# A change to a kernel

A Trainium2 kernel in raw Bass. Each change is traced through the code before it is run; then its result is given, and at the end why.

## The inputs

From the reference program:

~~~python
D_MODEL = 1024
BATCH = 1
SEQ = 512
DEPTH = 2
DEC_BATCH = 1
DEC_SEQ = 512
PAST_LEN = 128
GRID_W = 64
EPS = 1e-6
MLA_HEADS = 8
QK_NOPE = 64
QK_ROPE = 32
V_DIM = 64
Q_LORA = 256
KV_LORA = 256
ROPE_THETA = 10000.0
ATTN_BLOCK = 128
MLA_WIDTH = MLA_HEADS * V_DIM
NA_HEADS = 8
NA_DIM = 64
NA_WIN_H = 8
NA_WIN_W = 16
NA_WIDTH = NA_HEADS * NA_DIM
MIX0_WIDTH = MLA_WIDTH + NA_WIDTH
IN0_SIZES = (Q_LORA, KV_LORA, QK_ROPE, NA_WIDTH, NA_WIDTH, NA_WIDTH, MIX0_WIDTH)
IN0_WIDTH = sum(IN0_SIZES)
ML_HEADS = 4
ML_INNER = 2 * D_MODEL
ML_DIM = ML_INNER // ML_HEADS
ML_CONV = 5
QKV_BLOCK = 4
QKV_NB = ML_INNER // QKV_BLOCK
ML_CHUNK = 128
N_EVEN = (DEPTH + 1) // 2
N_ODD = DEPTH // 2
kernel_name = 'hybrid_mla_natten_mlstm_encoder'
~~~

The reference program's inputs, by name, type and shape:

~~~text
x_prompt: float32 [1, 512, 1024]
x_sample: float32 [1, 512, 1024]
c_prompt: float32 [1, 1024]
c_sample: float32 [1, 1024]
g_norm: float32 [2, 1024]
w_ada: float32 [2, 1024, 3072]
b_ada: float32 [2, 3072]
g_final: float32 [1024]
w_in0: float32 [1, 1024, 3104]
g_qlat: float32 [1, 256]
g_kvlat: float32 [1, 256]
w_uq: float32 [1, 256, 768]
w_ukv: float32 [1, 256, 1024]
na_rpb: float32 [1, 8, 15, 31]
w_out0: float32 [1, 1024, 1024]
w_in1: float32 [1, 1024, 4096]
conv_w: float32 [1, 5, 2048]
conv_b: float32 [1, 2048]
w_q: float32 [1, 512, 4, 4]
w_k: float32 [1, 512, 4, 4]
w_v: float32 [1, 512, 4, 4]
w_gate: float32 [1, 6144, 16]
b_gate: float32 [1, 16]
g_mh: float32 [1, 2048]
skip: float32 [1, 2048]
w_out1: float32 [1, 2048, 1024]
~~~

## The kernel

This version passes the check below. Parts that the changes do not touch are left out, as marked.

~~~python
import concourse.bass as bass
from concourse import mybir
F32 = mybir.dt.float32
F32R = mybir.dt.float32r
ALU = mybir.AluOpType
ACT = mybir.ActivationFunctionType
AX = mybir.AxisListType
P = 128
D = 1024
T = 512
G = 2
DC = D // P
TM = T // P
EPS = 1e-6
LAT = 256
HEADS = 8
# ... lines 17 to 19 left out
GRID_W = 64
ROWS = T // GRID_W
WIN_W = 16
INNER = 2048
IC = INNER // P
ML_H = 4
HC = IC // ML_H
ML_D = INNER // ML_H
TAPS = 5
NEG = -1e30
RPB_R, RPB_C = 15, 31
PADW = 128
BANDS = 14
VA = dict(c=(0, 16), gn=(16, 32), bada=(32, 80), gfin=(80, 88), gq=(88, 90), gkv=(90, 92), convb=(92, 108))
VB = dict(convw=(0, 80), gmh=(80, 96), skip=(96, 112))
CONST = {}
_at = 0
for _n, _w in (("ident", P), ("perm", P), ("ones", P), ("cos", T), ("sin", T), ("dmf", P), ("dmb", P),
               ("sel", 8 * P), ("band", GRID_W), ("blk", 32), ("mf", 1), ("mb", 1), ("eps", 1), ("one", 1), ("mhalf", 1)):
    CONST[_n] = (_at, _at + _w)
    _at += _w
CONST_W = _at
B_LAT, B_NAQK, B_NAV, B_KR = 0, 4, 12, 16
B_GATE, B_OUT0 = 17, 25
B_XM, B_Z, B_OUT1 = 33, 49, 65
B_END = 81
SLOTS = 3
# ... lines 47 to 52 stand in the diff
        if name not in sems:
            sems[name] = nc.alloc_semaphore(name)
        return sems[name]
    free = [0]
    nc.alloc_sbuf_tensor("arena", [P, 53200], F32)
    arena_at = nc.sbuf_base - 4 * 53200
    def take(n, at=None):
        lo = free[0] if at is None else at
        if at is None:
            free[0] += (n + 7) // 8 * 8
        assert lo + n <= 53200, (lo, n)
        return nc.alloc_sbuf_tensor_at(f"at_{lo}_{n}", [P, n], F32, offset=arena_at + 4 * lo)[:, :]
    def chunks(ap, w):
        return ap.rearrange("p (c w) -> p c w", w=w)
    def take_r(name, n, at=None):
        lo = free[0] if at is None else at
# ... lines 69 to 72 left out
    const = take(CONST_W)
    def cst(name, rows=P):
        a, b = CONST[name]
        return const[0:rows, a:b]
    ident = cst("ident")
# ... lines 78 to 81 left out
    rsg = take(TM)
    modg = take(2 * 24).rearrange("p (l c) -> p l c", l=2)
    sclg = take(2 * DC).rearrange("p (l c) -> p l c", l=2)
    bif = take(2)
    Gt = chunks(take(IC * P), P)
# ... lines 87 to 99 stand in the diff
        free[0] = LAYER
    at_layer()
    rowsA, rowsB = take(P), take(P)
    siluc = take(DC * G)
    padt = take(PADW)
    rpbt = take(32)
    Araw = take(3 * 64).rearrange("p (w c i) -> p w c i", w=3, i=4)
    X = take(3 * IC * P).rearrange("p (w c m) -> p w c m", w=3, m=P)
    wg = chunks(take(3 * IC * 16), 16)
# ... lines 109 to 113 left out
    PROLOGUE_END = free[0]
# ... lines 115 to 129 left out
    k_lo = free[0]
# ... lines 131 to 134 left out
    rinv = take(64)
    q_lo = free[0]
    qcat = chunks(take(8 * T), T)
    otok = chunks(take(4 * D), D)
# ... lines 139 to 146 stand in the diff
    dg = take(T, at=q_lo)
    navT = chunks(take(2 * T, at=n_lo + 3 * 4 * T + 8 * T), T)
    lnl = chunks(take(2 * T, at=q_lo + 4 * T), T)
    lrs = chunks(take(2 * T, at=q_lo + 6 * T), T)
    qpe = chunks(take(2 * T, at=o_lo + 6 * T), T)
    def pair(name, hi_at, lo_at, n=DC):
        return (chunks(take_r(name + "_hi", n * T, at=hi_at), T), chunks(take_r(name + "_lo", n * T, at=lo_at), T))
    h_A = pair("h_a", k_lo, o_lo)
    h_D = pair("h_d", n_lo, n_lo + DC * T)
    o_D = pair("o_d", n_lo + 2 * DC * T, q_lo)
    assert n_lo + 3 * DC * T <= q_lo
    at_layer()
# ... lines 159 to 190 stand in the diff
        return PS[n][:, :]
    def va(name, n=0):
        return vecA[:, VA[name][0] + n:VA[name][0] + n + 1]
    def vb(name, n=0):
        return vecB[:, VB[name][0] + n:VB[name][0] + n + 1]
    def w_src(b):
        def cut(w, lo, n=P):
            return w[:, lo:lo + n].rearrange("(k p) n -> p k n", p=P)
# ... lines 199 to 218 left out
    def act_split_first(act, b):
        act.wait_ge(sem("w_first"), 16 * SLOTS)
        act.activation(whi[:, b], wring[:, b], ACT.Copy).then_inc(sem("w_hi_first"), 1)
    def dve_split_first(dve, b):
        dve.wait_ge(sem("w_hi_first"), b + 1)
        dve.tensor_tensor(wlo[:, b], wring[:, b], whi[:, b].bitcast(F32), ALU.subtract).then_inc(sem("w_lo_first"), 1)
    def wait_split(pe, b):
        if b < PAIRS:
            pe.wait_ge(sem("w_lo_first"), PAIRS)
        else:
            pe.wait_ge(sem("w_lo"), b + 1 - PAIRS)
    def act_split(act, b):
        if b >= B_END:
            return
        if b < SLOTS:
            act.wait_ge(sem("w_first"), 16 * SLOTS)
        else:
            act.wait_ge(sem(f"w_in{b % SLOTS}"), 16 * (b // SLOTS))
        act.wait_ge(sem("blk_done"), b - PAIRS + 1)
        act.activation(whi[:, b % PAIRS], wring[:, b % SLOTS], ACT.Copy).then_inc(sem("w_hi"), 1)
# ... lines 239 to 243 left out
            .then_inc(sem("w_lo"), 1)
    ADA = 2 * DC
    with nc.Block() as block:
# ... lines 247 to 255 left out
                sp.dma_start(xin[:, m], xs[0, m * P:(m + 1) * P, :]).then_inc(sem("x_in"), 16)
# ... lines 257 to 263 left out
        def _(pool):
# ... lines 265 to 274 left out
            lo = GRID_W - WIN_W
# ... lines 276 to 290 left out
            pool.tensor_tensor(flat, flat, cst("mhalf").to_broadcast([P, TM * G]), ALU.pow).then_inc(sem("p_rsx"), 1)
        @block.vector
        def _(dve):
# ... lines 294 to 299 left out
            def mod_columns(dve, l):
                dve.wait_ge(sem("p_modT"), l + 1)
                lo = VA["bada"][0] + 24 * l
# ... lines 303 to 332 left out
            lo = VA["gn"][0]
# ... lines 334 to 345 left out
            act.wait_ge(sem("x_in"), 16 * TM)
# ... lines 347 to 357 left out
        def _(pe):
            def ada(l, between=None):
# ... lines 360 to 362 left out
                for k in range(DC):
                    b = DC * l + k
                    pe.wait_ge(sem(f"p_w{b % 4}"), 16 * (b // 4 + 1))
                    for n in range(6):
                        lo = 32 * (n % 4)
# ... lines 368 to 387 left out
            def ada_T(l):
                pe.wait_ge(sem("p_modrow"), 6 * (l + 1))
                for c in range(3 * DC):
                    at = G * c
# ... lines 392 to 403 left out
    def stream_weights(sp, consumed_to):
        while streamed[0] < min(consumed_to + PAIRS + SLOTS, B_END):
            b = streamed[0]
            if b - SLOTS >= PAIRS:
                sp.wait_ge(sem("w_lo"), b - SLOTS + 1 - PAIRS)
            sp.dma_start(wring[:, b % SLOTS], w_src(b)).then_inc(sem(f"w_in{b % SLOTS}"), 16)
            streamed[0] += 1
    def three(pe, o, stationary, moving, first, final):
        pe.matmul(o, stationary[0], moving[0], start=first, stop=False)
        pe.matmul(o, stationary[0], moving[1], start=False, stop=False)
        return pe.matmul(o, stationary[1], moving[0], start=False, stop=final)
# ... lines 415 to 418 left out
                pool.tensor_copy(acc, sqb[:, 0]).then_inc(sem("sq_added"), 1)
            else:
                pool.wait_ge(sem("sq_added"), (DC - 1) * (n - 1) + c)
                pool.tensor_tensor(acc, acc, sqb[:, c % 2], ALU.add).then_inc(sem("sq_added"), 1)
    def pe_mean_square(pe, n, bank, sqb):
        pe.wait_ge(sem("sq_added"), (DC - 1) * n)
        pe.matmul(ps(bank), cst("ones"), acc, start=True, stop=False)
        pe.wait_ge(sem("sq_done"), DC * n)
        pe.matmul(ps(bank), cst("ones"), sqb[:, (DC - 1) % 2], start=False, stop=True).then_inc(sem("ms_full"), 1)
    def act_rstd(act, n, bank, ln_t):
        act.activation(warm, cst("one"), ACT.Ln).then_inc(sem("warm"), 1)
        act.wait_ge(sem("ms_full"), n)
        act.activation(ln_t, ps(bank), ACT.Ln, bias=cst("eps"), scale=1.0 / D).then_inc(sem("ln_done"), 1)
        act.wait_ge(sem("ln_done"), n)
        act.activation(rstd, ln_t, ACT.Exp, scale=-0.5).then_inc(sem("rstd_done"), 1)
# ... lines 434 to 444 left out
                dve.wait_ge(sem("h_hi"), DC * n + k + 1)
# ... lines 446 to 449 left out
    def act_h(act, n, l, h, which=range(DC)):
        for c in which:
            act.wait_ge(sem("h_scaled"), DC * n + c + 1)
            act.activation(h[0][:, c], htmp[:, c % 2], ACT.Identity, bias=modg[:, l, c:c + 1]).then_inc(sem("h_hi"), 1)
# ... lines 454 to 463 left out
                last.then_inc(sem("blk_done"), 1)
# ... lines 465 to 469 left out
        last.then_inc(sem("blk_done"), 1)
# ... lines 471 to 475 left out
    with nc.Fori(0, G) as g:
        with nc.Block() as block:
            @block.sync
            def _(sp):
                stream_weights(sp, 3)
                for k in range(2):
                    for dst, w, a, e in ((uq[:, k, 0:512], w_uq, 0, NOPE), (uq[:, k, 512:768], w_uq, NOPE, QK),
                                         (ukv[:, k, 0:512], w_ukv, 0, NOPE), (ukv[:, k, 512:1024], w_ukv, NOPE, NOPE + VD)):
                        src = w[k * P:(k + 1) * P, :].rearrange("p (h d) -> p h d", h=HEADS)[:, :, a:e]
# ... lines 485 to 488 left out
                pe.wait_ge(sem("x_in"), 16 * TM)
# ... lines 490 to 492 left out
                        pe.matmul(ps(4), cst("ones"), dg, start=True, stop=True).then_inc(sem("rs_full"), 1)
# ... lines 494 to 514 left out
                                last = pe.matmul(ps(5 + n), cst("ones"), lsq[:, 2 * n + c], start=(c == 0), stop=(c == 1))
# ... lines 516 to 527 left out
            def evacuate(copy, b):
                src = ps(b % 4)
# ... lines 530 to 573 left out
                    dve.wait_ge(sem("blk_done"), b + 1)
# ... lines 575 to 601 left out
                            act.activation(lnl[:, n], ps(5 + n), ACT.Ln, bias=cst("eps"), scale=1.0 / LAT)\
# ... lines 603 to 606 left out
                    act.wait_ge(sem("blk_done"), b + 1)
# ... lines 608 to 613 left out
        with nc.Block() as block:
# ... lines 615 to 630 left out
            def _(dve):
# ... lines 632 to 639 left out
                for h in range(HEADS):
                    k, lo = h // 4, 32 * (h % 4)
# ... lines 642 to 661 left out
                sp.sem_clear(sem("x_in"))
# ... lines 663 to 698 left out
        UN = 2 * HEADS * TM
        with nc.Block() as block:
            SB = (0, 1, 6, 7)
            LT, LV = 2, 4
            @block.sync
            def _(sp):
                for h in range(HEADS):
                    if h >= 2:
                        sp.wait_ge(sem("c_bias"), TM * (h - 1))
                    for rr in range(2):
                        src = bass.AP(tensor=rpb_pad.tensor, offset=h * RPB_R * PADW + (1 - rr) * PADW,
# ... lines 710 to 756 left out
            def _(dve):
                for i in range(UN + LV):
                    if i < UN:
                        u, m = divmod(i, TM)
                        dve.wait_ge(sem("c_s"), i + 1)
                        src = ps(SB[i % 4])
                        if u >= HEADS:
# ... lines 764 to 770 left out
                            bias = T2[:, h % 2].rearrange("p (e k) -> p e k", k=GRID_W)[:, e:e + ROWS, ::-1]
# ... lines 772 to 774 left out
                            src = sb[:, i % 2]
# ... lines 776 to 786 left out
            def _(act):
                for i in range(UN + LT):
                    if i < UN:
# ... lines 790 to 792 left out
                        src = ps(SB[i % 4]) if i < UN // 2 else sb[:, i % 2]
                        act.activation(Pt[:, i % 3], src, ACT.Exp, bias=nmx[:, i:i + 1],
                                       accum_out=rsum[:, i:i + 1]).then_inc(sem("c_exp"), 1)
# ... lines 796 to 815 left out
                        last.then_inc(sem("blk_done"), 1)
# ... lines 817 to 819 left out
                pe.wait_ge(sem("sq_added"), (DC - 1) * n)
# ... lines 821 to 823 left out
                        last = pe.matmul(ps(0)[:, m:m + 1], part[:, m * P:(m + 1) * P], cst("ones")[:, 0:1],
                                         start=(k == 0), stop=(k == 1))
# ... lines 826 to 830 left out
                    dve.wait_ge(sem("blk_done"), b0 + kblocks * (j + 1))
# ... lines 832 to 839 left out
                        act.wait_ge(sem("sq_added"), (DC - 1) * (n - 1) + j - 1)
# ... lines 841 to 845 left out
        with nc.Block() as block:
# ... lines 847 to 869 left out
                    act.wait_ge(sem("blk_done"), B_GATE + c + 1)
# ... lines 871 to 876 left out
            def _(dve):
                dve_h(dve, 1, 0, h_D)
                for c in range(DC):
# ... lines 880 to 882 left out
                    dve.tensor_tensor(otmp[:, c % 2], ps(c % 2), sg0[:, c % 2], ALU.mult).then_inc(sem("d_tmp"), 1)
# ... lines 884 to 888 left out
        E_BANK, GATE_BANK = 4, 7
# ... lines 890 to 899 left out
        def act_up(act):
            act_rstd(act, 1, 0, lnv1)
            act_h(act, 2, 1, h_E)
            for c in range(IC + 1):
                if c < IC:
                    act.wait_ge(sem("blk_done"), B_XM + c + 1)
                    act.activation(xm[:, c], ps(E_BANK + c % 3), ACT.Copy).then_inc(sem("e_xm"), 1)
                    act_split(act, B_XM + c + PAIRS)
                if c >= 1:
                    act.wait_ge(sem("e_conv"), TAPS * c)
                    act.activation(xc[:, c - 1], yconv[:, (c - 1) % 2], ACT.Silu, bias=va("convb", c - 1))\
                        .then_inc(sem("e_xc"), 1)
        def dve_up(dve):
            dve.wait_ge(sem("rstd_done"), 2)
            dve_h(dve, 2, 1, h_E)
            for c in range(IC):
                src, y = ps(E_BANK + c % 3), yconv[:, c % 2]
                dve_split(dve, B_XM + c + PAIRS)
                dve.wait_ge(sem("e_xm"), c + 1)
                if c >= 2:
                    dve.wait_ge(sem("e_xc"), c - 1)
                dve.tensor_scalar(y, src, vb("convw", 2 * IC + c), None, ALU.mult).then_inc(sem("e_conv"), 1)
                for n, t in enumerate((0, 1, 3, 4)):
                    d = t - 2
                    lo, hi = max(0, -d), T - max(0, d)
# ... lines 925 to 931 stand in the diff
                last = pe.matmul(ps(GATE_BANK)[0:40], Weff[:, 2 * c + a], src[:, c],
# ... lines 933 to 954 stand in the diff
                ins.then_inc(sem("f_dve"), 1)
                dve.wait_ge(sem("f_dve"), n[0])
            def blend(o, fwd, bwd):
                link(dve.tensor_scalar(o, fwd, cst("mf", 8), None, ALU.mult))
                link(dve.scalar_tensor_tensor(o, bwd, cst("mb", 8), o, ALU.mult, ALU.add))
            dve.memset(gOnes, 1.0)
            dve.wait_ge(sem("f_pre"), 1)
            link(dve.tensor_scalar(gF, ps(GATE_BANK)[32:40], bif[0:8, 1:2], None, ALU.add))
            dve.scalar_tensor_tensor(gE, gF, -1.0, gF, ALU.mult, ALU.max).then_inc(sem("f_abs"), 1)
            dve.tensor_scalar(gI, ps(GATE_BANK)[0:8], bif[0:8, 0:1], None, ALU.add).then_inc(sem("f_gI"), 1)
# ... lines 965 to 1143 stand in the diff
                def link(ins):
# ... lines 1145 to 1211 stand in the diff
            @block.sync
            def _(sp):
                stream_weights(sp, B_END)
                sp.wait_ge(sem("blk_done"), B_OUT1)
                for m in range(TM):
                    sp.dma_start(xin[:, m], xs[G - 1, m * P:(m + 1) * P, :]).then_inc(sem("x_in"), 16)
                sp.wait_ge(sem("w_lo"), B_END - PAIRS)
# ... lines 1219 to 1234 left out
            def _(act):
                act_h(act, 3, 1, h_E)
                for c in range(IC):
                    act.wait_ge(sem("blk_done"), B_Z + c + 1)
                    act.activation(sg1[:, c % 2], ps(1 + c % 3), ACT.Silu).then_inc(sem("h_sg"), 1)
                    act_split(act, B_Z + c + PAIRS)
                    act.wait_ge(sem("h_tmp"), c + 1)
                    act.activation(u_H[0][:, c], utmp[:, c % 2], ACT.Copy).then_inc(sem("h_uhi"), 1)
                h_act(act)
            @block.vector
            def _(dve):
                dve_h(dve, 3, 1, h_E)
                for c in range(IC):
# ... lines 1248 to 1254 stand in the diff
                        .then_inc(sem("h_u"), 1)
                h_dve(dve)
        with nc.Block() as block:
            def bank(n):
                return ps(1 + n % 7)
            @block.scalar
            def _(act):
                act.activation(warm, cst("one"), ACT.Ln).then_inc(sem("warm"), 1)
                act.wait_ge(sem("ms_full"), 2)
                act.activation(lnv1[:, 0:TM], ps(0)[:, 0:TM], ACT.Ln, bias=cst("eps"), scale=1.0 / D)\
                    .then_inc(sem("i_ln"), 1)
                act.wait_ge(sem("i_ln"), 1)
                act.activation(yrs, lnv1[:, 0:TM], ACT.Exp, scale=-0.5).then_inc(sem("i_rs"), 1)
# ... lines 1268 to 1301 left out
                sp.wait_ge(sem("x_in"), 16 * TM)
# ... lines 1303 to 1305 left out
def constants():
# ... lines 1307 to 1326 left out
    sel = np.zeros((8, 8, P))
# ... lines 1328 to 1331 left out
    lo = np.clip(col - WIN_W // 2, 0, GRID_W - WIN_W)
# ... lines 1333 to 1369 left out
~~~

## The check

Each version is built for the chip and then run in the instruction-level simulator with its race detector on. The run must end, and the outputs must be finite and agree with the reference within bounds. A version can fail by a data race, a semaphore race, a deadlock, NaN or inf, wrong values, a read of memory that it has not written, or a refusal by the build. The simulator fills memory that was never written with NaN and refuses most reads of bytes that still belong to an earlier tile.

## Change 1, to the kernel above

~~~diff
--- before.py
+++ after.py
@@ -47,6 +47,7 @@
 PAIRS = 2
 def trunk(nc, xs, vec_srcs, w_ada, w_in0, w_uq, w_ukv, rpb, w_out0, w_in1, w_q, w_k, w_v, w_gate, b_gate,
           w_out1, const_in, out):
+    a_rows = nc.dram_tensor("a_rows", (2 * ML_H, T), F32, kind="Internal").ap()
     rpb_pad = nc.dram_tensor("rpb_pad", (HEADS * RPB_R, PADW), F32, kind="Internal").ap()
     sems = {}
     def sem(name):
@@ -87,13 +88,16 @@
     BDv = chunks(take(IC * P), P)
     Weff = chunks(take(2 * IC * 40), 40)
     xT = chunks(take(DC * T), T)
+    htmp_lo = free[0]
     htmp = chunks(take(2 * T), T)
     rstd = take(T)
     yrs = take(TM)
     warm = take(1)
     whi = take_r("w_hi", PAIRS * DC * P).rearrange("p (s k n) -> p s k n", s=PAIRS, k=DC)
     wlo = take_r("w_lo", PAIRS * DC * P).rearrange("p (s k n) -> p s k n", s=PAIRS, k=DC)
+    ring_lo = free[0]
     wring = take(SLOTS * DC * P).rearrange("p (s k n) -> p s k n", s=SLOTS, k=DC)
+    acc_lo = free[0]
     acc = take(T)
     LAYER = free[0]
     def at_layer():
@@ -139,8 +143,8 @@
     sg0 = chunks(take(2 * T, at=LAYER), T)
     otmp = chunks(take(2 * T, at=LAYER + 2 * T), T)
     o_lo = q_lo + 8 * T
-    xin = chunks(take(4 * D, at=o_lo), D)
-    assert PROLOGUE_END <= o_lo
+    xin = chunks(take(4 * D, at=53200 - 4 * D), D)
+    assert PROLOGUE_END <= 53200 - 4 * D
     t0 = chunks(take(3 * T, at=o_lo), T)
     t1 = chunks(take(3 * T, at=o_lo + 3 * T), T)
     lsq = chunks(take(4 * T, at=q_lo), T)
@@ -159,32 +163,32 @@
     xm = chunks(take(IC * T), T)
     xc = chunks(take(IC * T), T)
     L1 = free[0]
+    h_E = pair("h_e", L1, L1 + DC * T)
+    free[0] = L1 + 2 * DC * T
+    yconv = chunks(take(2 * T, at=free[0]), T)
     sq1 = chunks(take(2 * T), T)
+    sg1 = chunks(take(2 * T), T)
     lnv1 = take(T)
-    utmp = chunks(take(2 * T), T)
-    yconv = chunks(take(2 * T), T)
-    sg1 = chunks(take(2 * T), T)
-    h_E = pair("h_e", free[0], free[0] + DC * T)
+    utmp = htmp
     u_H = pair("u_h", LAYER, LAYER + IC * T, n=IC)
-    assert free[0] + 2 * DC * T <= 53200
-    free[0] = L1
-    Vt = chunks(take(4 * T), T)
-    kk = chunks(take(4 * T), T)
-    Pd = take(2 * 1280)
-    Dm = chunks(take(4 * T), T)
-    Mm = chunks(take(2 * T), T)
-    nf = take(T)
-    hs = chunks(take(4 * T), T)
-    denr = take(T)
-    mrow = take(T)
+    Vs = pair("v_g", L1, L1 + 4 * T, n=4)
+    kks = pair("kk_g", L1 + 8 * T, L1 + 12 * T, n=4)
+    pts = pair("pt_g", L1 + 8 * T, L1 + 12 * T, n=4)
+    Pn = chunks(take(4 * T, at=L1 + 16 * T), T)
+    gA = take(T, at=L1 + 20 * T)[0:8, :]
+    xcs = pair("xc_g", L1 + 21 * T, L1 + 25 * T, n=4)
+    assert L1 + 29 * T <= 53200
+    Dm = chunks(take(4 * T, at=ring_lo), T)
+    Am = chunks(take(2 * T, at=ring_lo + 4 * T), T)
+    Abc = chunks(take(2 * T, at=htmp_lo), T)
+    g_rows = [take(T, at=L1 + (16 + n) * T) for n in range(4)] + [take(T, at=ring_lo + n * T) for n in range(2)]
+    free[0] = acc_lo
     cols = take(64).rearrange("p (m k r) -> p m k r", m=4, k=2)
-    den = take(8)
+    den = chunks(take(8), 2)
     bnst = take(4 * 6)
     mv = take(8).rearrange("p (m k) -> p m k", k=2)
-    hrs = take(4)
-    hln = take(4)
-    free[0] = L1
-    g_rows = [take(T, at=L1 + T * (8 + n)) for n in range(14)]
+    hrs = take(8)
+    hln = take(8)
     yst = chunks(take(4 * D, at=LAYER), D)
     PS = [nc.alloc_psum_tensor(f"ps{n}", [P, T], F32) for n in range(8)]
     def ps(n):
@@ -925,7 +929,7 @@
                     dve.wait_ge(sem("e_conv"), TAPS * c + n + 1)
                     dve.scalar_tensor_tensor(y[:, lo:hi], src[:, lo + d:hi + d], vb("convw", t * IC + c),
                                              y[:, lo:hi], ALU.mult, ALU.add).then_inc(sem("e_conv"), 1)
-        (gI, gF, gE, gL, gLF, gOnes, gBf, gBr, gB, gA, gMf, gMr, gBM, gFl) = [r[0:8, :] for r in g_rows]
+        gI, gF, gE, gB, gR, gOnes = [r[0:8, :] for r in g_rows]
         def pe_gates(pe, c):
             pe.wait_ge(sem("e_xc"), c + 1)
             for a, src in ((0, xc), (1, xm)):
@@ -933,22 +937,15 @@
                                  start=(c == 0 and a == 0), stop=(c == IC - 1 and a == 1))
             if c == IC - 1:
                 last.then_inc(sem("f_pre"), 1)
-        def pe_gate_columns(pe):
-            pe.wait_ge(sem("f_fl"), 1)
-            for m in range(TM):
-                pe.transpose(ps(3)[:, 16 * m:16 * m + 8], gA[:, m * P:(m + 1) * P], ident[0:8, 0:8])
-                last = pe.transpose(ps(3)[:, 16 * m + 8:16 * m + 16], gFl[:, m * P:(m + 1) * P], ident[0:8, 0:8])
-            last.then_inc(sem("f_cols"), 1)
-            pe.wait_ge(sem("f_colc"), 1)
         def act_gates(act):
             act.wait_ge(sem("f_abs"), 1)
             act.activation(gE, gE, ACT.Exp, scale=-1.0).then_inc(sem("f_act"), 1)
             act.wait_ge(sem("f_act"), 1)
-            act.activation(gL, gE, ACT.Ln, bias=cst("one", 8)).then_inc(sem("f_act"), 1)
+            act.activation(gE, gE, ACT.Ln, bias=cst("one", 8)).then_inc(sem("f_act"), 1)
         def act_floor(act):
             act.wait_ge(sem("f_bm"), 1)
-            act.activation(gFl, gBM, ACT.Exp, scale=-1.0).then_inc(sem("f_fl"), 1)
-        def dve_gates(dve, meanwhile):
+            act.activation(gE, gE, ACT.Exp, scale=-1.0).then_inc(sem("f_fl"), 1)
+        def dve_gates(dve, meanwhile, then):
             n = [0]
             def link(ins):
                 n[0] += 1
@@ -965,179 +962,232 @@
             meanwhile()
             dve.wait_ge(sem("f_gI"), 1)
             dve.wait_ge(sem("f_act"), 2)
-            link(dve.scalar_tensor_tensor(gLF, gF, 0.0, gL, ALU.min, ALU.subtract))
-            dve.tensor_tensor_scan(gBf, gOnes, gLF, 0.0, ALU.mult, ALU.add)
-            link(dve.tensor_tensor_scan(gBr[:, ::-1], gOnes, gLF[:, ::-1], 0.0, ALU.mult, ALU.add))
-            blend(gB, gBf, gBr)
+            link(dve.scalar_tensor_tensor(gF, gF, 0.0, gE, ALU.min, ALU.subtract))
+            dve.tensor_tensor_scan(gB, gOnes, gF, 0.0, ALU.mult, ALU.add)
+            link(dve.tensor_tensor_scan(gR[:, ::-1], gOnes, gF[:, ::-1], 0.0, ALU.mult, ALU.add))
+            blend(gB, gB, gR)
             link(dve.tensor_tensor(gA, gI, gB, ALU.subtract))
-            dve.tensor_tensor_scan(gMf, gOnes, gA, 0.0, ALU.mult, ALU.max)
-            link(dve.tensor_tensor_scan(gMr[:, ::-1], gOnes, gA[:, ::-1], 0.0, ALU.mult, ALU.max))
-            blend(mrow[0:8, :], gMf, gMr)
-            dve.tensor_tensor(gBM, gB, mrow[0:8, :], ALU.add).then_inc(sem("f_bm"), 1)
+            dve.sem_inc(sem("f_a"), 1)
+            dve.tensor_tensor_scan(gI, gOnes, gA, 0.0, ALU.mult, ALU.max)
+            link(dve.tensor_tensor_scan(gR[:, ::-1], gOnes, gA[:, ::-1], 0.0, ALU.mult, ALU.max))
+            blend(gI, gI, gR)
+            dve.tensor_tensor(gE, gB, gI, ALU.add).then_inc(sem("f_bm"), 1)
+            then()
             dve.wait_ge(sem("f_cols"), 1)
-            dve.tensor_copy(cols.rearrange("p m k r -> p (m k r)"), ps(3)[:, 0:64]).then_inc(sem("f_colc"), 1)
-        OFF = ((0, 512, 896, 1152), (0, 128, 384, 768))
-        def span(d, j):
-            return (j * P, T) if d == 0 else (0, (j + 1) * P)
-        def Pw(d, j):
-            lo, hi = span(d, j)
-            return Pd[:, 1280 * d + OFF[d][j]:1280 * d + OFF[d][j] + hi - lo]
+            src = ps(4)[:, 0:64].rearrange("p (m k r) -> p m k r", m=4, k=2)
+            dve.tensor_scalar(cols[:, :, 0], src[:, :, 0], -1.0, None, ALU.mult).then_inc(sem("f_colc"), 1)
+            dve.tensor_copy(cols[:, :, 1], src[:, :, 1]).then_inc(sem("f_colc"), 1)
+        def reach(d, i):
+            return (0, (i + 1) * P) if d == 0 else (i * P, T)
         with nc.Block() as block:
             @block.sync
             def _(sp):
-                stream_weights(sp, B_Z)
+                stream_weights(sp, B_Z - SLOTS)
+                sp.wait_ge(sem("f_a"), 1)
+                sp.dma_start(a_rows, gA).then_inc(sem("g_ar"), 16)
+                sp.wait_ge(sem("g_ar"), 16)
+                for h in range(ML_H):
+                    if h == 0:
+                        sp.wait_ge(sem("e_xc"), IC)
+                    else:
+                        sp.wait_ge(sem("g_D"), 14 * h)
+                        sp.wait_ge(sem("g_Am"), 2 * h)
+                    for d in range(2):
+                        r = 4 * d + h
+                        sp.dma_start(Abc[:, d], a_rows[r:r + 1, :].to_broadcast([P, T])).then_inc(sem("g_ab"), 16)
             @block.gpsimd
             def _(pool):
+                def split_x(h, c):
+                    n = h * HC + c
+                    pool.wait_ge(sem("e_xc"), n + 1)
+                    if h == 0 and c == 0:
+                        pool.wait_ge(sem("h_hi"), 3 * DC)
+                    if h > 0:
+                        pool.wait_ge(sem("g_s"), 4 * h)
+                    pool.tensor_copy(xcs[0][:, c], xc[:, n]).then_inc(sem("g_xh"), 1)
+                    pool.wait_ge(sem("g_xh"), n + 1)
+                    pool.tensor_tensor(xcs[1][:, c], xc[:, n], xcs[0][:, c].bitcast(F32), ALU.subtract)\
+                        .then_inc(sem("g_xs"), 1)
+                def masked(h):
+                    pool.wait_ge(sem("g_ab"), 32 * (h + 1))
+                    if h > 0:
+                        pool.wait_ge(sem("g_D"), 14 * h)
+                    else:
+                        pool.wait_ge(sem("w_lo"), B_Z)
+                    for d in range(2):
+                        mask = cst("dmf" if d else "dmb").unsqueeze(1).to_broadcast([P, TM, P])
+                        pool.tensor_tensor(chunks(Am[:, d], P), chunks(Abc[:, d], P), mask, ALU.subtract)\
+                            .then_inc(sem("g_Am"), 1)
+                def norm_factors(h, m):
+                    n = 4 * h + m
+                    pool.wait_ge(sem("g_mv"), n + 1)
+                    pool.tensor_scalar(hln[:, m:m + 1], mv[:, m, 1:2], cst("eps"), None, ALU.add).then_inc(sem("g_ln"), 1)
+                    pool.wait_ge(sem("g_ln"), n + 1)
+                    pool.tensor_tensor(hrs[:, m:m + 1], hln[:, m:m + 1], cst("mhalf"), ALU.pow).then_inc(sem("g_rp"), 1)
+                    pool.wait_ge(sem("g_rp"), n + 1)
+                    pool.tensor_scalar(hrs[:, 4 + m:5 + m], mv[:, m, 0:1], hrs[:, m:m + 1], -1.0, ALU.mult, ALU.mult)\
+                        .then_inc(sem("g_rs"), 1)
+                for c in range(HC):
+                    split_x(0, c)
+                masked(0)
+                for c in range(HC):
+                    split_x(1, c)
+                masked(1)
                 for h in range(ML_H):
-                    pool.wait_ge(sem("g_s"), 4 * h + 4)
+                    for c in range(HC):
+                        if h + 2 < ML_H:
+                            split_x(h + 2, c)
+                        norm_factors(h, c)
                     for c in range(HC):
                         n = h * HC + c
+                        pool.wait_ge(sem("g_kf"), n + 1)
                         pool.tensor_scalar(xc[:, n], xc[:, n], vb("skip", n), None, ALU.mult)\
                             .then_inc(sem("g_skx"), 1)
-                    pool.wait_ge(sem("g_mv"), 4 * h + 4)
-                    pool.tensor_scalar(hln, mv[:, :, 1], cst("eps"), None, ALU.add).then_inc(sem("g_ln"), 1)
-                    pool.wait_ge(sem("g_ln"), h + 1)
-                    pool.tensor_tensor(hrs, hln, cst("mhalf").to_broadcast([P, TM]), ALU.pow).then_inc(sem("g_rs"), 1)
+                    if h + 2 < ML_H:
+                        masked(h + 2)
             @block.tensor
             def _(pe):
-                def prep(h):
-                    for n in range(8):
-                        if h == 0 and n == 4:
-                            pe_gates(pe, IC - 2)
-                            pe_gates(pe, IC - 1)
-                        if h == 0 and n >= 2:
-                            if n - 2 < 4:
-                                pe.wait_ge(sem("g_v"), n - 1)
-                            else:
-                                pe.wait_ge(sem("g_kk"), n - 5)
-                        if h > 0:
-                            if n < 2:
-                                if h >= 2:
-                                    pe.wait_ge(sem("g_u"), HC * (h - 2) + 3 + n)
-                                else:
-                                    pe.wait_ge(sem("g_kk"), 3 + n)
-                            elif n < 6:
-                                pe.wait_ge(sem("g_v"), 4 * h + n - 1)
-                            else:
-                                pe.wait_ge(sem("g_kk"), 4 * h + n - 5)
-                        o = ps(n % 2)
-                        if n < 4:
-                            for c in range(HC):
-                                last = pe.matmul(o[:, c * P:(c + 1) * P], xm[:, h * HC + c, n * P:(n + 1) * P],
-                                                 BDv[:, h * HC + c], start=True, stop=True)
-                            last.then_inc(sem("g_vf"), 1)
+                def keys(h):
+                    for c in range(HC):
+                        n = h * HC + c
+                        if h == 1:
+                            pe.wait_ge(sem("f_gI"), 1)
+                        elif h > 1:
+                            pe.wait_ge(sem("g_hn"), 4 * (h - 2) + c + 1)
+                        pe.wait_ge(sem("e_xc"), n + 1)
+                        pe.matmul(ps(c + (4 if h else 0)), Gt[:, n], xc[:, n], start=True, stop=True)\
+                            .then_inc(sem("g_kf"), 1)
+                def token_values(h):
+                    for n in range(TM):
+                        if h == 0:
+                            pe.wait_ge(sem("g_kk"), n + 1)
+                        elif h + 1 < ML_H:
+                            pe.wait_ge(sem("g_kk"), 4 * (h + 1) + n + 1)
                         else:
-                            c = h * HC + n - 4
-                            pe.matmul(o, Gt[:, c], xc[:, c], start=True, stop=True).then_inc(sem("g_kf"), 1)
-                def maxima(h):
-                    for d in range(2):
-                        if h > 0:
-                            pe.wait_ge(sem("g_D"), 14 * h)
-                            pe.wait_ge(sem("g_den"), h)
-                        r = 4 * d + h
-                        lo = CONST["sel"][0] + r * P
-                        last = pe.matmul(ps(2 + d), const[0:8, lo:lo + P], mrow[0:8, :], start=True, stop=True)
-                    last.then_inc(sem("g_mf"), 1)
+                            pe.wait_ge(sem("g_hn"), 4 * (h - 1) + n + 1)
+                        o = ps(n + (4 if h else 0))
+                        for c in range(HC):
+                            last = pe.matmul(o[:, c * P:(c + 1) * P], xm[:, h * HC + c, n * P:(n + 1) * P],
+                                             BDv[:, h * HC + c], start=True, stop=True)
+                        last.then_inc(sem("g_vf"), 1)
                 def scores(h):
-                    for j in range(TM):
-                        if j == 0:
-                            pe.wait_ge(sem("g_kk"), 4 * h + 4)
-                        if h == 0 and j == TM - 1:
-                            pe.wait_ge(sem("f_gI"), 1)
-                        if h > 0:
-                            pe.wait_ge(sem("g_hs"), 4 * (h - 1) + (3 if j < 2 else 4))
+                    pe.wait_ge(sem("g_kk"), 4 * h + 4)
+                    pe.wait_ge(sem("g_xs"), 4 * h + 4)
+                    for i in range(TM):
+                        if h == 0:
+                            pe.wait_ge(sem("g_v"), i + 1)
+                        else:
+                            pe.wait_ge(sem("g_P"), 8 * (h - 1) + 2 * (i + 1))
                         for c in range(HC):
-                            last = pe.matmul(ps(4 + j), kk[:, c, j * P:(j + 1) * P], xc[:, h * HC + c],
-                                             start=(c == 0), stop=(c == HC - 1))
+                            last = three(pe, ps(i), (xcs[0][:, c, i * P:(i + 1) * P], xcs[1][:, c, i * P:(i + 1) * P]),
+                                         (kks[0][:, c], kks[1][:, c]), c == 0, c == HC - 1)
                         last.then_inc(sem("g_s"), 1)
+                def gate_columns():
+                    pe.wait_ge(sem("f_fl"), 1)
+                    pe.wait_ge(sem("g_kk"), 4 + 1)
+                    for m in range(TM):
+                        pe.transpose(ps(4)[:, 16 * m:16 * m + 8], gI[:, m * P:(m + 1) * P], ident[0:8, 0:8])
+                        last = pe.transpose(ps(4)[:, 16 * m + 8:16 * m + 16], gE[:, m * P:(m + 1) * P], ident[0:8, 0:8])
+                    last.then_inc(sem("f_cols"), 1)
+                def turn(h):
+                    pe.wait_ge(sem("g_Pn"), 4 * h + 4)
+                    for s in range(TM):
+                        if h == 0:
+                            pe.wait_ge(sem("g_kk"), 4 + s + 1)
+                            pe.wait_ge(sem("f_colc"), 2)
+                        else:
+                            pe.wait_ge(sem("g_u"), 4 * (h - 1) + s + 1)
+                        for i in range(TM):
+                            last = pe.transpose(ps(4 + s)[:, i * P:(i + 1) * P], Pn[:, i, s * P:(s + 1) * P], ident)
+                        last.then_inc(sem("g_t"), 1)
                 def values(h):
-                    pe.wait_ge(sem("g_P"), 8 * h + 8)
                     pe.wait_ge(sem("g_v"), 4 * h + 4)
-                    def weighted(d, m, o, rhs):
-                        js = range(0, m + 1) if d == 0 else range(m, TM)
-                        for j in js:
-                            lo = m * P - span(d, j)[0]
-                            last = pe.matmul(o, Pw(d, j)[:, lo:lo + P], rhs(j), start=(j == js[0]), stop=(j == js[-1]))
-                        return last
-                    for n in range(TM):
-                        for d in range(2):
-                            j = n if d == 0 else TM - 1 - n
-                            lo, hi = span(d, j)
-                            last = pe.matmul(ps(2 + d)[32 * d:32 * d + 1, lo:hi], cst("ones")[:, 0:1], Pw(d, j),
-                                             start=(n == 0), stop=(n == TM - 1))
-                    last.then_inc(sem("g_denr"), 1)
+                    pe.wait_ge(sem("g_pt"), 4 * h + 4)
                     for m in range(TM):
-                        if m >= 2:
-                            pe.wait_ge(sem("g_hs"), 4 * h + m - 1)
-                        for d in range(2):
-                            last = weighted(d, m, ps(4 + 2 * (m % 2) + d), lambda j: Vt[:, j])
+                        for s in range(TM):
+                            last = three(pe, ps(4 + m), (pts[0][:, s, m * P:(m + 1) * P], pts[1][:, s, m * P:(m + 1) * P]),
+                                         (Vs[0][:, s], Vs[1][:, s]), s == 0, s == TM - 1)
                         last.then_inc(sem("g_num"), 1)
-                        if m == 0:
-                            pe.wait_ge(sem("g_denc"), 2 * h + 2)
-                            for d in range(2):
-                                for k in range(TM):
-                                    last = pe.transpose(ps(2 + d)[:, k:k + 1], denr[32 * d:32 * d + 1, k * P:(k + 1) * P],
-                                                        cst("ones")[32 * d:32 * d + 1, 0:1])
-                            last.then_inc(sem("g_denf"), 1)
                 def back(h):
                     pe.wait_ge(sem("g_hn"), 4 * h + 4)
                     for c in range(HC):
-                        n = h * HC + c
-                        if c < 2:
-                            pe.wait_ge(sem("g_kk"), 4 * min(h + 2, ML_H) - 1 + c)
-                        else:
-                            pe.wait_ge(sem("g_u"), n - 1)
+                        if h + 1 < ML_H:
+                            pe.wait_ge(sem("g_v"), 4 * (h + 1) + c + 1)
                         for m in range(TM):
-                            last = pe.transpose(ps(c % 2)[:, m * P:(m + 1) * P], hs[:, m, c * P:(c + 1) * P], ident)
+                            last = pe.transpose(ps(4 + c)[:, m * P:(m + 1) * P],
+                                                xm[:, h * HC + m, c * P:(c + 1) * P], ident)
                         last.then_inc(sem("g_tr"), 1)
                 pe_up(pe)
-                prep(0)
+                keys(0)
+                token_values(0)
+                pe_gates(pe, IC - 2)
+                pe_gates(pe, IC - 1)
+                scores(0)
+                keys(1)
+                gate_columns()
                 for h in range(ML_H):
-                    scores(h)
-                    if h == 0:
-                        pe_gate_columns(pe)
-                        maxima(0)
+                    if h + 1 < ML_H:
+                        scores(h + 1)
+                    turn(h)
                     values(h)
+                    if h + 2 < ML_H:
+                        keys(h + 2)
                     if h + 1 < ML_H:
-                        prep(h + 1)
-                        maxima(h + 1)
+                        token_values(h + 1)
                     back(h)
             @block.scalar
             def _(act):
-                def copy_v(h):
-                    for m in range(4):
-                        act.wait_ge(sem("g_vf"), 4 * h + m + 1)
-                        if h > 0 and m == 0:
-                            act.wait_ge(sem("g_num"), 4 * h)
-                        act.activation(Vt[:, m], ps(m % 2), ACT.Copy).then_inc(sem("g_v"), 1)
+                def hi_keys(h):
+                    for c in range(HC):
+                        act.wait_ge(sem("g_kf"), 4 * h + c + 1)
+                        if h == 0 and c == 0:
+                            act.wait_ge(sem("blk_done"), B_Z)
+                        if h == 1 and c == 0:
+                            act.wait_ge(sem("g_s"), 4)
+                        act.activation(kks[0][:, c], ps(c + (4 if h else 0)), ACT.Copy).then_inc(sem("g_kh"), 1)
+                def hi_values(h):
+                    for n in range(TM):
+                        act.wait_ge(sem("g_vf"), 4 * h + n + 1)
+                        act.activation(Vs[0][:, n], ps(n + (4 if h else 0)), ACT.Copy).then_inc(sem("g_vh"), 1)
+                def decay(h, i):
+                    if i == 0:
+                        act.wait_ge(sem("g_Am"), 2 * h + 2)
+                    if h == 0 and i == 0:
+                        act.wait_ge(sem("f_colc"), 2)
+                    if 4 * h + i >= 2:
+                        act.wait_ge(sem("g_Pn"), 4 * h + i - 1)
+                    for d in range(2):
+                        a = cols[:, i, 0, 4 * d + h:4 * d + h + 1]
+                        sl = Dm[:, 2 * (i % 2) + d]
+                        act.activation(sl[:, i * P:(i + 1) * P], Am[:, d, i * P:(i + 1) * P], ACT.Exp, bias=a)\
+                            .then_inc(sem("g_D"), 1)
+                        lo, hi = (0, i * P) if d == 0 else ((i + 1) * P, T)
+                        if hi > lo:
+                            act.activation(sl[:, lo:hi], Abc[:, d, lo:hi], ACT.Exp, bias=a).then_inc(sem("g_D"), 1)
+                def normalise(h, m):
+                    act.wait_ge(sem("g_rs"), 4 * h + m + 1)
+                    act.activation(xm[:, h * HC + m], ps(4 + m), ACT.Identity, bias=hrs[:, 4 + m:5 + m],
+                                   scale=hrs[:, m:m + 1]).then_inc(sem("g_hn"), 1)
                 act_up(act)
-                copy_v(0)
+                hi_keys(0)
                 act_gates(act)
+                hi_values(0)
                 act_floor(act)
+                hi_keys(1)
+                for i in range(TM):
+                    decay(0, i)
                 for h in range(ML_H):
-                    act.wait_ge(sem("g_mf"), h + 1)
-                    act.wait_ge(sem("g_Mm"), 2 * h + 2)
-                    for j in range(TM):
-                        if j >= 2 or h > 0:
-                            act.wait_ge(sem("g_P"), 8 * h + 2 * (j - 1))
-                        for d in range(2):
-                            lo, hi = span(d, j)
-                            a = cols[:, j, 0, 4 * d + h:4 * d + h + 1]
-                            sl = Dm[:, 2 * (j % 2) + d]
-                            act.activation(sl[:, j * P:(j + 1) * P], Mm[:, d, j * P:(j + 1) * P], ACT.Exp, bias=a,
-                                           scale=-1.0).then_inc(sem("g_D"), 1)
-                            lo, hi = (lo + P, hi) if d == 0 else (lo, hi - P)
-                            if hi > lo:
-                                act.activation(sl[:, lo:hi], ps(2 + d)[:, lo:hi], ACT.Exp, bias=a, scale=-1.0)\
-                                    .then_inc(sem("g_D"), 1)
-                    act.wait_ge(sem("g_den"), h + 1)
-                    for m in range(TM):
-                        act.wait_ge(sem("g_num"), 4 * h + m + 1)
-                        if m or h:
-                            act.wait_ge(sem("g_hs"), 4 * h + m)
-                        act.activation(nf, ps(4 + 2 * (m % 2)), ACT.Copy, scale=den[:, m:m + 1]).then_inc(sem("g_nf"), 1)
+                    for s in range(TM):
+                        act.wait_ge(sem("g_t"), 4 * h + s + 1)
+                        act.activation(pts[0][:, s], ps(4 + s), ACT.Copy).then_inc(sem("g_ph"), 1)
+                    for i in range(TM):
+                        if h + 1 < ML_H:
+                            decay(h + 1, i)
+                        normalise(h, i)
+                    if h + 2 < ML_H:
+                        hi_keys(h + 2)
                     if h + 1 < ML_H:
-                        copy_v(h + 1)
+                        hi_values(h + 1)
             @block.vector
             def _(dve):
                 dves = [0]
@@ -1145,67 +1195,70 @@
                     dves[0] += 1
                     ins.then_inc(sem("g_dve"), 1)
                     dve.wait_ge(sem("g_dve"), dves[0])
-                def copy_k(h):
-                    if h == 0:
-                        dve.wait_ge(sem("e_xc"), IC)
+                def lo_keys(h):
                     for c in range(HC):
-                        dve.wait_ge(sem("g_kf"), 4 * h + c + 1)
-                        dve.tensor_copy(kk[:, c], ps(c % 2)).then_inc(sem("g_kk"), 1)
-                def maxima(h):
-                    dve.wait_ge(sem("g_mf"), h + 1)
+                        dve.wait_ge(sem("g_kh"), 4 * h + c + 1)
+                        dve.tensor_tensor(kks[1][:, c], ps(c + (4 if h else 0)), kks[0][:, c].bitcast(F32), ALU.subtract)\
+                            .then_inc(sem("g_kk"), 1)
+                def lo_values(h):
+                    for n in range(TM):
+                        dve.wait_ge(sem("g_vh"), 4 * h + n + 1)
+                        dve.tensor_tensor(Vs[1][:, n], ps(n + (4 if h else 0)), Vs[0][:, n].bitcast(F32), ALU.subtract)\
+                            .then_inc(sem("g_v"), 1)
+                def weights(h, i):
+                    n = 4 * h + i
+                    dve.wait_ge(sem("g_s"), n + 1)
+                    dve.wait_ge(sem("g_D"), 14 * h + (3, 7, 11, 14)[i])
+                    sl = [Dm[:, 2 * (i % 2) + d] for d in range(2)]
                     for d in range(2):
-                        mask = cst("dmb" if d else "dmf").unsqueeze(1).to_broadcast([P, TM, P])
-                        dve.tensor_tensor(chunks(Mm[:, d], P), chunks(ps(2 + d), P), mask, ALU.add)\
-                            .then_inc(sem("g_Mm"), 1)
+                        lo, hi = reach(d, i)
+                        dve.scalar_tensor_tensor(sl[d][:, lo:hi], ps(i)[:, lo:hi], ML_D ** -0.5, sl[d][:, lo:hi],
+                                                 ALU.mult, ALU.mult, accum_out=den[:, i, d:d + 1]).then_inc(sem("g_P"), 1)
+                    dve.wait_ge(sem("g_P"), 2 * n + 2)
+                    floor = cols[:, i, 1].rearrange("p (d r) -> p d r", d=2)[:, :, h]
+                    r = den[:, i]
+                    t = hln[:, 4:6]
+                    link(dve.scalar_tensor_tensor(t, r, -1.0, floor, ALU.mult, ALU.max))
+                    link(dve.tensor_tensor(r, r, t, ALU.max))
+                    link(dve.reciprocal(r, r))
+                    if h > 0 and i == 0:
+                        dve.wait_ge(sem("g_t"), 4 * h)
+                    lo, hi = i * P, (i + 1) * P
+                    ins = dve.tensor_scalar(Pn[:, i, 0:hi], sl[0][:, 0:hi], r[:, 0:1], None, ALU.mult)
+                    if hi < T:
+                        dve.tensor_scalar(Pn[:, i, hi:T], sl[1][:, hi:T], r[:, 1:2], None, ALU.mult)
+                    link(ins)
+                    dve.scalar_tensor_tensor(Pn[:, i, lo:hi], sl[1][:, lo:hi], r[:, 1:2], Pn[:, i, lo:hi],
+                                             ALU.mult, ALU.add).then_inc(sem("g_Pn"), 1)
+                def stats(h, m):
+                    dve.wait_ge(sem("g_num"), 4 * h + m + 1)
+                    link(dve.bn_stats(bnst[:, 6 * m:6 * m + 6], ps(4 + m)))
+                    if h > 0:
+                        dve.wait_ge(sem("g_rs"), 4 * (h - 1) + m + 1)
+                    dve.bn_aggr(mv[:, m], bnst[:, 6 * m:6 * m + 6]).then_inc(sem("g_mv"), 1)
                 dve_up(dve)
-                dve_gates(dve, lambda: copy_k(0))
-                maxima(0)
+                lo_keys(0)
+                dve_gates(dve, lambda: lo_values(0), lambda: lo_keys(1))
+                for i in range(TM):
+                    weights(0, i)
                 for h in range(ML_H):
-                    nD = 14 * h
-                    for j in range(TM):
-                        dve.wait_ge(sem("g_s"), 4 * h + j + 1)
-                        nD += 3 if j in (0, TM - 1) else 4
-                        dve.wait_ge(sem("g_D"), nD)
-                        for d in range(2):
-                            lo, hi = span(d, j)
-                            dve.scalar_tensor_tensor(Pw(d, j), ps(4 + j)[:, lo:hi], ML_D ** -0.5,
-                                                     Dm[:, 2 * (j % 2) + d, lo:hi], ALU.mult, ALU.mult)\
-                                .then_inc(sem("g_P"), 1)
-                    dve.wait_ge(sem("g_denr"), h + 1)
-                    for d in range(2):
-                        dve.tensor_copy(denr[32 * d:32 * d + 1, :], ps(2 + d)[32 * d:32 * d + 1]).then_inc(sem("g_denc"), 1)
-                    dve.wait_ge(sem("g_denf"), h + 1)
-                    if h:
-                        dve.wait_ge(sem("g_nf"), 4 * h)
-                    for d in range(2):
-                        dd = den[:, TM * d:TM * d + TM]
-                        link(dve.scalar_tensor_tensor(dd, ps(2 + d)[:, 0:TM], -1.0, cols[:, :, 1, 4 * d + h],
-                                                      ALU.mult, ALU.max))
-                        link(dve.tensor_tensor(dd, ps(2 + d)[:, 0:TM], dd, ALU.max))
-                    dve.reciprocal(den, den).then_inc(sem("g_den"), 1)
-                    dve.wait_ge(sem("g_den"), h + 1)
-                    for m in range(TM):
-                        dve.wait_ge(sem("g_nf"), 4 * h + m + 1)
-                        if h > 0 and m == 0:
-                            dve.wait_ge(sem("g_tr"), 4 * h)
-                        dve.scalar_tensor_tensor(hs[:, m], ps(4 + 2 * (m % 2) + 1), den[:, 4 + m:5 + m], nf,
-                                                 ALU.mult, ALU.add).then_inc(sem("g_hs"), 1)
-                        dve.wait_ge(sem("g_hs"), 4 * h + m + 1)
-                        link(dve.bn_stats(bnst[:, 6 * m:6 * m + 6], hs[:, m]))
-                        dve.bn_aggr(mv[:, m], bnst[:, 6 * m:6 * m + 6]).then_inc(sem("g_mv"), 1)
-                    dve.wait_ge(sem("g_mv"), 4 * h + 4)
-                    dve.wait_ge(sem("g_rs"), h + 1)
-                    for m in range(TM):
-                        dve.tensor_scalar(hs[:, m], hs[:, m], mv[:, m, 0:1], hrs[:, m:m + 1], ALU.subtract, ALU.mult)\
-                            .then_inc(sem("g_hn"), 1)
+                    for s in range(TM):
+                        dve.wait_ge(sem("g_ph"), 4 * h + s + 1)
+                        dve.tensor_tensor(pts[1][:, s], ps(4 + s), pts[0][:, s].bitcast(F32), ALU.subtract)\
+                            .then_inc(sem("g_pt"), 1)
+                    for i in range(TM):
+                        if h + 1 < ML_H:
+                            weights(h + 1, i)
+                        stats(h, i)
+                    if h + 2 < ML_H:
+                        lo_keys(h + 2)
                     if h + 1 < ML_H:
-                        copy_k(h + 1)
-                        maxima(h + 1)
+                        lo_values(h + 1)
                     for c in range(HC):
                         n = h * HC + c
                         dve.wait_ge(sem("g_tr"), n + 1)
                         dve.wait_ge(sem("g_skx"), n + 1)
-                        dve.scalar_tensor_tensor(xm[:, n], ps(c % 2), vb("gmh", n), xc[:, n], ALU.mult, ALU.add)\
+                        dve.scalar_tensor_tensor(xc[:, n], ps(4 + c), vb("gmh", n), xc[:, n], ALU.mult, ALU.add)\
                             .then_inc(sem("g_u"), 1)
         with nc.Block() as block:
             h_pe, h_dve, h_act = residual(2, B_OUT1, 2, u_H, 1, sq1, "h_u")
@@ -1248,7 +1301,7 @@
                     dve.wait_ge(sem("h_sg"), c + 1)
                     if c >= 2:
                         dve.wait_ge(sem("h_u"), c - 1)
-                    dve.tensor_tensor(utmp[:, c % 2], xm[:, c], sg1[:, c % 2], ALU.mult).then_inc(sem("h_tmp"), 1)
+                    dve.tensor_tensor(utmp[:, c % 2], xc[:, c], sg1[:, c % 2], ALU.mult).then_inc(sem("h_tmp"), 1)
                     dve_split(dve, B_Z + c + PAIRS)
                     dve.wait_ge(sem("h_uhi"), c + 1)
                     dve.tensor_tensor(u_H[1][:, c], utmp[:, c % 2], u_H[0][:, c].bitcast(F32), ALU.subtract)\
~~~

### Trace

1. Hunks in order.
   - DRAM scratch `a_rows` is added.
   - Marks `htmp_lo`, `ring_lo` and `acc_lo` are added.
   - `xin` moves to `53200 - 4 * D`.
   - The layer-1 layout is rebuilt: `h_E` at L1, `yconv`/`sq1` sharing L1+16T, `utmp = htmp`, and Vs, kks/pts, Pn, gA, xcs, Dm/Am (ring) and Abc (htmp). Small tiles go at `acc_lo`.
   - Gate rows shrink to six and run in place.
   - The mLSTM block is rewritten with query rows on partitions, hi/lo operand pairs and banks 0-3 for scores and head 0's keys and token values, 4-7 for the rest.
   - The last hunk reads `xc` instead of `xm`.

2. Space. Constants take 2789 words, rounded to 2792. The small tiles rsg, modg, sclg and bif add 80; Gt, BDv and Weff add 5376; xT 4096, htmp 1024, rstd 512, yrs and warm 16. whi and wlo add 4096, the ring 3072, acc 512. That is 21576 words plus the unprinted takes of lines 78 to 81, where vecA and vecB must be at least 108 and 112 wide. With 224 for those two, LAYER is 21800, L1 is 38184 and L1+29T is 53032. In bytes this is 212128 of 212800, 672 bytes free. The unseen takes could use that; the printed lines show no excess.

3. Does `xin` meet anything live? It starts at 49104. The assert gives 49104 ≥ L1+21T, and lnv1 ends there, so in the last-projection block only the dead xcs lies under it. In the loop, `otok` must end by 53200, so o_lo ≤ 49104. Overlap with `h_A` lo was complete before; exact ordering is in lines left out.

4. Ring reuse. `stream_weights(sp, B_Z - SLOTS)` streams to B_Z+2, so blocks up to 50, and `w_lo` ends at 51-2 = 49 = B_Z. Am waits `sem("w_lo"), B_Z`; Dm follows it through `g_Am`. gR and gOnes use slot 0, last read by DVE for block 48 before the memset. Dm (4T) plus Am (2T) equals 3072 words, exactly the ring.

5. Gate rows. gI and gF cover yconv, and their first writes follow `f_pre`, which follows the last `e_xc`. `blend(gB, gB, gR)` is in place with a link after each operation. gA is linked before `dve.sem_inc(sem("f_a"), 1)`, so the DMA reads finished data; `g_ar` 16 precedes the broadcast loads. Pn overwrites gI..gB only after DVE's `f_cols` wait, hence after the transposes read them.

6. Does the shared `yconv`/`sq1` address matter? yconv ends before the gate rows, and the printed use of sq1 is in the next block. Acc's small tiles begin with cols, written after `f_cols`; the matmul reading acc finished before `ms_full`, which rstd and everything after it depend on.

7. First head. `keys(0)` fills banks 0-3. ACT waits `blk_done` B_Z before writing kks over h_E, then DVE subtracts and raises `g_kk`. `token_values(0)` refills bank n after `g_kk` n+1. The two gate groups then give `f_pre`. ACT passes `act_gates`, then `hi_values(0)`; DVE's `meanwhile` takes `lo_values(0)`. `scores(0)` needs `g_v` i+1 and `g_xs` 4, and Pool has already split head 0. No cycle arises here.

8. `keys(1)` writes banks 4-7 after `f_gI`, which follows DVE's reads of gate bank 7. `hi_keys(1)` waits `g_s` 4, so kks of head 0 is free. `gate_columns` enters bank 4 after `g_kk` 5, and DVE drains columns after `lo_keys(1)`. `turn(0)` waits `f_colc` 2 and `g_kk` 4+s+1.

9. Mask orientation. Rows are now t, columns s. The old dmf, added to M with s on partitions, blocks columns below the row; the new forward case must block columns above it, which dmb does. The code takes `"dmf" if d else "dmb"` and subtracts. Bias is -M from cols. `reach` gives 0..(i+1)P forward and iP..T backward, and the ACT slices fill exactly those.

10. Counts. Per head decay raises 3, 4, 4, 3 = 14; `(3, 7, 11, 14)[i]` matches. Decay n=2 reuses slot 0 after `g_Pn` 1; n=4 after `g_Pn` 3. SP reloads Abc after `g_D` 14h and `g_Am` 2h, and Pool waits for the full `32 * (h + 1)`, so no partial DMA count is trusted.

11. `weights`. The product is accumulated into den and awaited through `g_P` 2n+2. The floor slice is [P,2]. Pn columns 0..hi and hi..T are both written, then the diagonal is added after `link(ins)`; the middle scaling retires before `g_Pn` in DVE order. For i=3 there is no second part. `scalar_tensor_tensor` has one PSUM input, which is legal; the Trainium skill does not say how its accumulator reduces, and summation is taken as the name's meaning.

12. Does pts destroy kks(h+1)? They share L1+8T. PE issues `scores(h + 1)` before `turn(h)`, and the Trainium skill's TensorE page says MATMULs start and complete in program order, so `g_t` covers those reads. In reverse, `keys(h + 2)` follows `values(h)`, so `g_kf` covers the pts reads. DVE's halves follow `g_kh` and `g_ph`.

13. Middle trip, h=0 tail. ACT does decay(1,0), normalise(0,0). DVE does weights(1,0), which needs `g_D` 17, then stats(0,0). Pool does split_x(2,0) after `g_s` 8, then norm_factors(0,0). Each needs only earlier items. `masked(2)` needs `g_D` 28, reached in this same loop. Its predecessor, the skip scaling, waits `g_kf` and follows Pool's own split, so xc is not spoiled early.

14. Banks 4-7 per head: turn, values (after `g_pt` 4), keys(h+2) after `g_hn`, token_values(h+1) after `g_kk`, back after `g_v`, next turn after `g_u`. At h=2 there are no keys(4); `token_values(3)` waits `g_hn` 8+n+1, covering stats too through `g_mv` and `g_rs`. At h=3 `back` relies on `g_hn` 16. Each handover closes.

15. `normalise` overwrites xm of head h after `g_num`, later in PE order than that head's `token_values` and all gates. mv reuse waits `g_rs`; hrs reuse follows `g_hn` through back, `g_u` and the next turn. DVE's t uses hln 4:6, Pool uses 0:4.

16. Last hunk. `u_H[1][:, c]` overlies xc[c], written after the product read it; u_H[0] overlies dead xm. utmp on htmp follows DVE's waits for the recomputed h. New semaphores must be cleared between the two loop trips; those lines are left out.

17. No printed line yields a race, cycle or unwritten read. The riskiest new access is pts over kks, closed by `scores(h + 1)` preceding `turn(h)` on PE. Remaining doubts are the 672 bytes and the accumulator form. The forecast is a pass.

Verdict before the run: it passes the check (chance of passing: 73 in 100).

### Result

The version passed the check.

## Why change 1 passed

A near version failed with a data race:

~~~text
RaceCondition: Single-core race (core 0)
WRITE(at_46224_4096_105) without proper synchronization with prior op READ(at_47568_1024_125) which is Pool instruction #149, but this WRITE is only synchronized with Pool instructions through #148. The current op is SDMA packets on HWDGE queue of SP (qSPDynamicHW) engines 0,1,2,3,4,5,6,7,8,9,10,11,12,13,14,15 (#147 on engine 0).
Prior Instruction I-7095 :  PL TensorTensor wait:S[sq_added]>=10 out=[dt.float32@at_21456_512_70_set:[[512, 128], [1, 512]]] in=[dt.float32@at_21456_512_70_set:[[512, 128], [1, 512]], dt.float32@at_47568_1024_125_set+512:[[1024, 128], [1, 512]]] op=AluOpType.add  update:S[sq_added]++1
[cut]
~~~

From that version to this one:

~~~diff
--- before.py
+++ after.py
@@ -144,6 +144,6 @@
     otmp = chunks(take(2 * T, at=LAYER + 2 * T), T)
     o_lo = q_lo + 8 * T
-    xin = chunks(take(4 * D, at=o_lo), D)
-    assert PROLOGUE_END <= o_lo
+    xin = chunks(take(4 * D, at=53200 - 4 * D), D)
+    assert PROLOGUE_END <= 53200 - 4 * D
     t0 = chunks(take(3 * T, at=o_lo), T)
     t1 = chunks(take(3 * T, at=o_lo + 3 * T), T)
@@ -166,9 +166,9 @@
     h_E = pair("h_e", L1, L1 + DC * T)
     free[0] = L1 + 2 * DC * T
-    yconv = chunks(take(2 * T), T)
+    yconv = chunks(take(2 * T, at=free[0]), T)
     sq1 = chunks(take(2 * T), T)
+    sg1 = chunks(take(2 * T), T)
     lnv1 = take(T)
-    utmp = chunks(take(2 * T), T)
-    sg1 = chunks(take(2 * T), T)
+    utmp = htmp
     u_H = pair("u_h", LAYER, LAYER + IC * T, n=IC)
     Vs = pair("v_g", L1, L1 + 4 * T, n=4)
~~~

The easiest place to break is the reload of `xin` for the next trip. After `sp.wait_ge(sem("blk_done"), B_OUT1)`, SP may start it while the last residual's squares are still being summed; that wait does not cover those sums, and the message finds the reload ordered after Pool only through #148.

In the near version `xin` stood at `o_lo`. The message prints it as `at_46224_4096`, words 46224 to 50320, and the buffer Pool reads as `at_47568_1024`, the size and place of `sq1`. Its `S[sq_added]>=10` fits `(DC - 1) * (n - 1) + c` with n=2, c=3, so the second residual. The missing Pool order is the message's own statement.

The addresses give L1: `acc` at 21456 puts LAYER at 21968 and L1 at 38352. Now `yconv` and `sq1` share 46544 to 47568, `sg1` ends at 48592 and `lnv1` at 49104. `xin` starts at `53200 - 4 * D` = 49104, so the reload clears them by zero words. Beneath it lies `xcs`, whose last PE reads come earlier on PE than the blocks counted to `B_OUT1`.

The move is what clears `sq1`: with the packing alone, `sq1` would still lie under `xin` (not run). With `xin` moved alone, `utmp` and `sg1` would have lain under it, but the printed code does not show that to be a race: DVE finishes with both in its loop, whose splits end at block 66, before the later splits that `stream_weights(sp, B_END)` waits for through `w_lo`. `utmp = htmp` is safe because `dve_h` waits on `h_hi`, which covers ACT's reads, before the scratch is written again, and DVE's own last reads are covered by its `h_sg` wait, which follows PE's waits on `h_lo`.

On a chip. No chip run of this version is shown, and a pass in the simulator leaves that open.

The trace in hindsight. The forecast was right. Step 3 decided it: the bound 49104 ≥ L1+21T and "only the dead xcs lies under it" are the closing facts, though the squares of `sq1` are not named there as the live reader. Step 17 ranks "pts over kks" as the riskiest access; the near run shows the `xin` reload was the closer one.

Step 2 is false in its totals: "LAYER is 21800", "L1 is 38184", "L1+29T is 53032" and "672 bytes free". The message's `acc` at 21456 gives 21968, 38352 and 53200, so 0 bytes are free. That step guessed the takes left out.

Steps 3 and 16 rest partly on left-out lines. The pass settles the space doubt, and in the simulator the accumulator form and semaphore reuse across the two trips.

To carry over. When a prefetch buffer is moved within a hand-placed arena, list every tile under its new range and check that the prefetch's wait covers each one's last reader on every engine, including side sums on Pool that a PE block count does not order.
